# A change to a kernel

A Trainium2 kernel in Tile. Each change is traced through the code before it is run; then its result is given, and at the end why.

## The inputs

From the reference program:

~~~python
D_MODEL = 1024
BATCH = 1
SEQ = 1024
DEPTH = 2
GRID_W = 64
CTX_LEN = 256
HEAD_DIM = 64
D_CONV = 512
CONV_K = 31
NA_HEADS = 8
NA_MAX_ROWS = 8
NA_COLS = 16
WA_HEADS = 8
WA_KV_HEADS = 2
WA_WINDOW = 128
WA_BLOCK = 128
ROPE_BASE = 10000.0
EPS = 1e-6
D_NA = NA_HEADS * HEAD_DIM
D_WA = WA_HEADS * HEAD_DIM
D_WA_KV = WA_KV_HEADS * HEAD_DIM
SPLIT_SIZES = (2 * D_CONV, D_CONV, D_NA, D_NA, D_NA, D_NA, D_WA, D_WA_KV, D_WA_KV, D_WA, 3 * D_MODEL)
D_IN = sum(SPLIT_SIZES)
SPLIT_POINTS = tuple(int(v) for v in np.cumsum(SPLIT_SIZES)[:-1])
SPLIT_STARTS = (0,) + SPLIT_POINTS
kernel_name = 'hybrid_conv_natten_swa_prefix_dit_block'
_drawn_inputs = setup_inputs
def setup_inputs(seed: int = 0) -> dict:
    key = jax.random.key(seed)
    ks = jax.random.split(key, 24)
    L = DEPTH
    def nrm(k, shape, s):
        return jax.random.normal(k, shape, jnp.float32) * s
    return {
        'x': nrm(ks[0], (BATCH, SEQ, D_MODEL), 1.0),
        'c': nrm(ks[1], (BATCH, D_MODEL), 1.0),
        'ctx': nrm(ks[2], (BATCH, CTX_LEN, D_MODEL), 1.0),
        'c_ctx': nrm(ks[3], (D_MODEL,), 1.0),
        'norm_g': 1.0 + nrm(ks[4], (L, D_MODEL), 0.02),
        'w_ada': nrm(ks[5], (L, D_MODEL, 3 * D_MODEL), 0.5 * D_MODEL ** -0.5),
        'b_ada': nrm(ks[6], (L, 3 * D_MODEL), 0.02),
        'w_in': nrm(ks[7], (L, D_MODEL, D_IN), D_MODEL ** -0.5),
        'conv_w': nrm(ks[8], (L, CONV_K, D_CONV), CONV_K ** -0.5),
        'conv_b': nrm(ks[9], (L, D_CONV), 0.02),
        'cln_g': 1.0 + nrm(ks[10], (L, D_CONV), 0.02),
        'cln_b': nrm(ks[11], (L, D_CONV), 0.02),
        'w_proj_a': nrm(ks[12], (L, D_CONV, D_MODEL), D_CONV ** -0.5),
        'na_q_norm': 1.0 + nrm(ks[13], (L, HEAD_DIM), 0.02),
        'na_k_norm': 1.0 + nrm(ks[14], (L, HEAD_DIM), 0.02),
        'na_rpb': nrm(ks[15], (L, NA_HEADS, 2 * NA_MAX_ROWS - 1, 2 * NA_COLS - 1), 0.1),
        'w_proj_b': nrm(ks[16], (L, D_NA, D_MODEL), D_NA ** -0.5),
        'wa_q_norm': 1.0 + nrm(ks[17], (L, HEAD_DIM), 0.02),
        'wa_k_norm': 1.0 + nrm(ks[18], (L, HEAD_DIM), 0.02),
        'wa_sink': nrm(ks[19], (L, WA_HEADS), 1.0),
        'w_proj_c': nrm(ks[20], (L, D_WA, D_MODEL), D_WA ** -0.5),
        'w_o': nrm(ks[21], (L, D_MODEL, D_MODEL), D_MODEL ** -0.5),
    }
def setup_inputs(seed=0):
    import zlib
    import numpy as np
    out = dict(_drawn_inputs(seed))
    spreads = {}
    factors = {'ctx': 4.247,
     'norm_g': 8.0,
     'b_ada': 5.991,
     'conv_b': 8.0,
     'cln_g': 8.0,
     'cln_b': 8.0,
     'na_q_norm': 8.0,
     'na_k_norm': 8.0,
     'na_rpb': 8.0,
     'wa_q_norm': 8.0,
     'wa_k_norm': 8.0,
     'wa_sink': 8.0}
    for name, (base, spread) in spreads.items():
        noise = np.random.default_rng([zlib.crc32(name.encode()), seed]).standard_normal(out[name].shape)
        drawn = base * np.exp(spread * noise) if base else spread * noise
        out[name] = jnp.asarray(drawn.astype(out[name].dtype))
    for name, factor in factors.items():
        out[name] = (out[name] * factor).astype(out[name].dtype)
    return out
~~~

## The kernel

This version passes the check below. Parts that the changes do not touch are left out, as marked.

~~~python
from contextlib import ExitStack
import numpy as np
import concourse.bass as bass
import concourse.tile as tile
from concourse import mybir
from concourse._compat import with_exitstack
F32 = mybir.dt.float32
F32R = mybir.dt.float32r
I32 = mybir.dt.int32
AF = mybir.ActivationFunctionType
ALU = mybir.AluOpType
AX = mybir.AxisListType
PSUM = bass.MemoryType.PSUM
DRAM = bass.MemoryType.DRAM
L = 2
D = 1024
S = 1024
NC = 256
T = S + NC
EPS = 1e-6
# ... lines 21 to 27 stand in the diff
ORDER = ("u1", "u2", "u3", "u4", "g0", "u5", "g1", "g2", "g3")
WF = 4
RF = 2
WU = 8
RU = 5
CVA = 2
EARLY = 3
END_NS = 4000.0
TL = 2
SOLO = 4
KC = 8
UW = 384
UC = 320
TAPS = 31
CPAD = 15
VP = 8
GROUPS = ((0, 512), (512, 512), (1024, 256))
@with_exitstack
def hybrid_block_kernel(
    ctx: ExitStack,
    tc: tile.TileContext,
    xT, cc, w_ada, b_ada, norm_g, wU, wG, wF, wP, wO,
    conv_w, conv_b, cln_g, cln_b,
# ... lines 51 to 54 left out
):
    nc = tc.nc
    def f32(ap):
        return ap.bitcast(F32)
    const = ctx.enter_context(tc.tile_pool(name="const", bufs=1))
    hpool = ctx.enter_context(tc.tile_pool(name="hpool", bufs=1))
    ps_mm = ctx.enter_context(tc.tile_pool(name="ps_mm", bufs=2, space=PSUM))
    ps_s = ctx.enter_context(tc.tile_pool(name="ps_s", bufs=1, space=PSUM))
    ps_t = ctx.enter_context(tc.tile_pool(name="ps_t", bufs=1, space=PSUM))
    ps_pv = ctx.enter_context(tc.tile_pool(name="ps_pv", bufs=1, space=PSUM))
    ps_tr = ctx.enter_context(tc.tile_pool(name="ps_tr", bufs=1, space=PSUM))
    dram = ctx.enter_context(tc.tile_pool(name="dram", bufs=1, space=DRAM))
    c_t = const.tile([128, KC, 2], F32, name="c_t")
    nc.sync.dma_start(out=c_t, in_=cc)
    ident = const.tile([128, 128], F32, name="ident")
    nc.sync.dma_start(out=ident, in_=ident_in)
    ones = const.tile([128, 128], F32, name="ones")
    nc.vector.memset(ones, 1.0)
    sc_t = const.tile([128, KC, 2], F32, name="sc_t")
    nc.scalar.activation(sc_t, c_t, AF.Tanh, scale=0.5)
    nc.vector.tensor_scalar(sc_t, sc_t, 0.5, 0.5, ALU.mult, ALU.add)
    nc.vector.tensor_tensor(sc_t, sc_t, c_t, ALU.mult)
    small = ctx.enter_context(tc.tile_pool(name="small", bufs=1))
    sp = ctx.enter_context(tc.tile_pool(name="sp", bufs=1))
# ... lines 79 to 84 stand in the diff
    def dump(name, ap):
        if dbg is not None and name in dbg:
            nc.sync.dma_start(out=dbg[name], in_=ap)
    def rsqrt(pool, v, y, tag, bufs):
        shape = list(v.shape)
        a = pool.tile(shape, F32, tag=tag, bufs=bufs, name="rs_a")
        nc.vector.tensor_scalar(a.bitcast(I32), v.bitcast(I32), 1, None, ALU.logical_shift_right)
        nc.vector.tensor_scalar(y.bitcast(I32), a.bitcast(I32), -1, 0x5F3759DF - (1 << 31), ALU.mult, ALU.add)
        for _ in range(3):
            nc.vector.scalar_tensor_tensor(a, y, 0.5, v, ALU.mult, ALU.mult)
            nc.vector.tensor_tensor(a, a, y, ALU.mult)
            nc.vector.scalar_tensor_tensor(y, a, 1.5, y, ALU.subtract, ALU.mult)
    mods = []
    for l in range(L):
        m = const.tile([128, 24, 2], F32, name=f"mod{l}")
        mods.append(m)
    def load_layer_consts(l):
        t = {}
        def ld(nm, src, shape):
            t[nm] = const.tile(shape, F32, tag="lc_" + nm, bufs=2, name=f"lc_{nm}{l}")
            nc.sync.dma_start(out=t[nm], in_=src)
        ld("b_ada", b_ada[l], [128, 24])
        ld("norm_g", norm_g[l], [128, KC])
# ... lines 108 to 122 left out
    def ada_wide(l, lc, pool):
        src = w_ada[l].rearrange("(k p) n -> p k n", p=128)
        g = const.tile([128, KC, 2], F32, tag="gcol", name=f"gcol{l}")
        def turn(j0, row):
# ... lines 127 to 129 left out
            nc.vector.tensor_tensor(
                mods[l][:, j0:j0 + 2, :], pt[:, 0:4].rearrange("p (j c) -> p j c", c=2),
                lc["b_ada"][:, j0:j0 + 2, None].to_broadcast([128, 2, 2]), ALU.add,
            )
            if j0 >= 8:
                gain_cols(l, lc, g, j0 - 8, 2)
        last = None
        for q in range(4):
            for j0 in (2 * q, 8 + 2 * q):
                ps = mm_tile("ada_ps")
                for k0 in range(0, KC, 4):
                    w = pool.tile([128, 4, 256], F32, tag="ada", bufs=6, name="w_ada_t")
                    nc.sync.dma_start(out=w, in_=src[:, k0:k0 + 4, j0 * 128:j0 * 128 + 256])
                    for k in range(4):
                        nc.tensor.matmul(
                            ps[0:2, 0:256], lhsT=sc_t[:, k0 + k, :], rhs=w[:, k, :],
                            start=(k0 + k == 0), stop=(k0 + k == KC - 1)
                        )
                row = pool.tile([2, 256], F32, tag="ada_r", bufs=2, name="ada_row")
                nc.vector.tensor_copy(row, ps[0:2, 0:256])
                if last is not None:
                    turn(*last)
                last = (j0, row)
                yield g
        turn(*last)
    def ada_block(l, lc, j0, px):
        src = w_ada[l].rearrange("(k p) n -> p k n", p=128)
        ncol = 1 if l == L - 1 and j0 >= 16 else 2
        acc = px.tile([128, 544], F32, tag="cva", bufs=CVA, name="ada_acc")
        av = acc[:, 0:512].rearrange("p (c n) -> p c n", c=2)
        for k0 in range(0, KC, 2):
            if k0 % 4:
                w = px.tile([128, 544], F32, tag="ln_s", name="w_ada_s")
            else:
                w = px.tile([128, 544], F32, tag="cvr", name="w_ada_s")
            wv = w[:, 0:512].rearrange("p (k n) -> p k n", k=2)
            nc.sync.dma_start(out=wv, in_=src[:, k0:k0 + 2, j0 * 128:j0 * 128 + 256])
            for k in range(k0, k0 + 2):
                for c in range(ncol):
                    s = sc_t[:, k, c:c + 1]
                    if k == 0:
# ... lines 171 to 179 stand in the diff
                nc.tensor.matmul(
                    pt[:, 2 * j + c:2 * j + c + 1], lhsT=av[:, c, j * 128:(j + 1) * 128], rhs=ones[:, 0:1],
                    start=True, stop=True
                )
        nc.vector.tensor_tensor(
            mods[l][:, j0:j0 + 2, 0:ncol], pt[:, 0:4].rearrange("p (j c) -> p j c", c=2)[:, :, 0:ncol],
            lc["b_ada"][:, j0:j0 + 2, None].to_broadcast([128, 2, ncol]), ALU.add,
        )
    def gain_cols(l, lc, g, k0, nk):
        nc.vector.scalar_tensor_tensor(
            g[:, k0:k0 + nk], mods[l][:, 8 + k0:8 + k0 + nk, :], 1.0,
            lc["norm_g"][:, k0:k0 + nk, None].to_broadcast([128, nk, 2]), ALU.add, ALU.mult
        )
    def split_tiles(gi):
        n = GROUPS[gi][1]
        hh = hpool.tile([128, KC, n], F32R, tag=f"hh{gi}", name=f"hh{gi}")
        hl = hpool.tile([128, KC, n], F32R, tag=f"hl{gi}", name=f"hl{gi}")
        return hh, hl
    class Norm:
        def __init__(self, gi, pool):
            self.gi, self.pool, self.n = gi, pool, GROUPS[gi][1]
            self.acc = pool.tile([128, 544], F32, tag=("cva", "cvr")[gi % 2], bufs=(CVA, 1)[gi % 2], name="sqa")[:, 0:self.n]
        def add(self, x, k):
# ... lines 203 to 207 left out
            nc.vector.tensor_tensor(self.acc, self.acc, sq[:, 0:self.n], ALU.add)
        def steps(self, l, xt, g):
            n, gi, pool = self.n, self.gi, self.pool
            nb = n // 128
            ps = ps_tr.tile([128, 512], F32, tag="tr", name="ss_ps")
            for j in range(nb):
                nc.tensor.matmul(
                    ps[:, j:j + 1], lhsT=self.acc[:, j * 128:(j + 1) * 128], rhs=ones[:, 0:1], start=True, stop=True
                )
            v = small.tile([128, 4], F32, tag="nv", bufs=2, name="n_var")[:, 0:nb]
            r = small.tile([128, 4], F32, tag="nr", bufs=2, name="n_rstd")[:, 0:nb]
            nc.vector.tensor_scalar(v, ps[:, 0:nb], 1.0 / D, EPS, ALU.mult, ALU.add)
            rsqrt(small, v, r, "na", 2)
            dg = pool.tile([128, 512], F32, tag="t", bufs=3, name="diag")
            for j in range(nb):
                nc.gpsimd.tensor_scalar(dg[:, j * 128:(j + 1) * 128], ident, r[:, j:j + 1], 1.0, ALU.mult, ALU.mult)
            yield
            ps = ps_tr.tile([128, 512], F32, tag="tr", name="sr_ps")
            nc.tensor.matmul(ps[:, 0:n], lhsT=ones, rhs=dg[:, 0:n], start=True, stop=True)
            nc.scalar.activation(self.acc, ps[:, 0:n], AF.Copy)
# ... lines 228 to 231 left out
            for k in range(KC):
                nc.vector.tensor_tensor(xt[:, k, :], xt[:, k, :], self.acc, ALU.mult)
                nc.gpsimd.tensor_scalar(
                    xt[:, k, :], xt[:, k, :], g[:, k, ci:ci + 1], mods[l][:, k, ci:ci + 1], ALU.mult, ALU.add
# ... lines 236 to 239 left out
    def unit_weights(src, pa):
        n = src.shape[2]
        ws = []
        for k in range(KC):
# ... lines 244 to 248 left out
            ws.append(w)
        return ws
    def wa_rope(v, t, pool, tab):
# ... lines 252 to 258 left out
        for e in range(2):
# ... lines 260 to 263 left out
            nc.gpsimd.tensor_tensor(vv[:, :, e, 1], a1[:, :, 1], a2[:, :, 0], ALU.add)
    def project_unit(l, u, h, pa, st, ws=None):
# ... lines 266 to 268 left out
        if ws is None:
            ws = unit_weights(wU[l, u], pa)
            yield SWITCH_NS
        ss = sp.tile([128, 10, 5], F32, tag="ss", bufs=2, name="ss")
# ... lines 273 to 275 left out
        late = []
        def send():
            while late:
                dst, src = late.pop(0)
                nc.sync.dma_start(out=dst, in_=src)
        for t in range(10):
# ... lines 282 to 284 left out
            ps = ps_mm.tile([128, 512], F32, tag="mm", name="u_ps")
            c0 = 0 if full else (128 if na else 256)
            for k in range(KC):
                for i, (a, b) in enumerate(((hh, 0), (hh, 1), (hl, 0))):
                    nc.tensor.matmul(
                        ps[:, c0:UW], lhsT=a[:, k, off * 128:(off + 1) * 128], rhs=ws[k][:, b, c0:UW],
# ... lines 291 to 297 left out
            nc.scalar.activation(sq[:, c0:nqk], ps[:, c0:nqk], AF.Square)
            nc.vector.tensor_reduce(
                ss[:, t, h0:nh], sq[:, c0:nqk].rearrange("p (h d) -> p h d", d=64), AX.X, ALU.add
            )
            stg = pa.tile([128, UC], F32, tag="stg", bufs=2, name="stg")
            if na:
                nc.scalar.activation(stg[:, c0:nqk], ps[:, c0:nqk], AF.Copy)
            else:
                nc.vector.tensor_tensor(
                    stg[:, c0:nqk].rearrange("p (h d) -> p h d", d=64),
                    ps[:, c0:nqk].rearrange("p (h d) -> p h d", d=64), st["gain"][:, h0:5, :], ALU.mult
# ... lines 309 to 311 left out
            late.append((qk_d[l][u][t * 128:(t + 1) * 128, c0:nqk], stg[:, c0:nqk]))
            vt = pa.tile([128, 2, 2, 64], F32R, tag="vr", bufs=2, name="vr")
            nv = 2 if na else 1
            pv = ps[:, nqk:UW].rearrange("p (a d) -> p a d", d=64)
            nc.scalar.activation(vt[:, 0:nv, 0, :], pv, AF.Copy)
            nc.vector.tensor_tensor(vt[:, 0:nv, 1, :], pv, f32(vt[:, 0:nv, 0, :]), ALU.subtract)
            late.append((v_d[l][u][t * 128:(t + 1) * 128, :], f32(vt[:, 0:nv]).rearrange("p a b d -> p (a b d)")))
# ... lines 319 to 322 left out
        nc.vector.tensor_scalar(var[:, :, 0:nh], ss[:, :, 0:nh], 1.0 / 64, EPS, ALU.mult, ALU.add)
        rsqrt(sp, var[:, :, 0:nh], rstd[:, :, 0:nh], "nwt", 1)
        st[u] = rstd
    def transposed(src, gi, na):
        t0, nt = ((0, 4), (4, 4), (8, 2))[gi]
        ps = ps_tr.tile([128, 512], F32, tag="tr", name="t_ps")
        for j in range(nt):
            to = ps[:, j * 128:(j + 1) * 128]
            if na and gi < 2:
                to = ps.rearrange("p (b t r c) -> p t r b c", b=8, t=4, r=2)[:, j]
            nc.tensor.transpose(to, src[:, t0 + j, :], ident)
        return ps
    GT = ((0, 4), (4, 8), (8, 10))
    def ordered(na, gi, src, *dst):
        o, n = GROUPS[gi]
        if not na or gi == 2:
            return [src] + [d[:, o:o + n] for d in dst]
        return [src.rearrange("p (b x) -> p b x", b=8)] + [
            d[:, 0:S].rearrange("p (b g x) -> p b g x", b=8, g=2)[:, :, gi] for d in dst
        ]
    def build_head(l, st, u, pb, half, na, kload=None, qload=None, scale=None):
# ... lines 344 to 347 left out
        if kload:
# ... lines 349 to 351 left out
            kh = pb.tile([128, T], F32R, tag="kh", bufs=2, name="kh")
            kl = pb.tile([128, T], F32R, tag="kl", bufs=2, name="kl")
# ... lines 354 to 359 left out
            def turn_k(gi):
                o, n = GROUPS[gi]
                ps = transposed(nm, gi, na)
                func = AF.Copy if isinstance(scale, float) else AF.Identity
                ps, hi, lo = ordered(na, gi, ps[:, 0:n], kh, kl)
                nc.scalar.activation(hi, ps, func, scale=scale)
                nc.vector.scalar_tensor_tensor(lo, ps, scale, f32(hi), ALU.mult, ALU.subtract)
# ... lines 367 to 372 left out
        qt = pb.tile([128, T], F32R, tag="qst", bufs=2, name="qst")
# ... lines 374 to 381 left out
        def turn_q(gi):
            o, n = GROUPS[gi]
            ps, hi, lo = ordered(na, gi, transposed(nmq, gi, na)[64 * half:64 * half + 64, 0:n], qt[0:64], qt[64:128])
            nc.scalar.activation(hi, ps, AF.Copy)
            nc.vector.tensor_tensor(lo, ps, f32(hi), ALU.subtract)
        parts += [(norm_q, turn_q, gi) for gi in range(3 if l == 0 else 2)]
        yield
        for n, (norm, _, gi) in enumerate(parts):
# ... lines 390 to 394 left out
    def na_build(l, head, st, lc, pb, hs):
# ... lines 396 to 398 left out
        yield from build_head(
            l, st, u, pb, hd, True, (128 + hd * 64, 2 + hd), (0, 0) if hd == 0 else None, lc["kg"]
        )
        nc.sync.dma_start(out=f32(vc), in_=vsrc[S:T, :].rearrange("(t p) c -> p t c", p=128))
        hs.update(kk=st["k"], qt=st["q"], vc=vc, vsrc=vsrc)
    def na_tiles(l, head, lc, pb, hs, bias_t, mask_t):
        u, hd = head // 2, head % 2
        kk, qt, vc, vsrc = hs["kk"], hs["qt"], hs["vc"], hs["vsrc"]
        dst = act_d["b"][u][64 * hd:64 * hd + 64]
        v4 = vsrc[0:S, :].rearrange("(r c) e -> r c e", c=64)
        vl = {8 + c: vc[:, c, :] for c in range(2)}
        for n2 in range(5 if l == 0 else 4):
            if n2 < 4:
                to = dst[:, 0:S].rearrange("p (g n x) -> p g n x", g=2, n=4)[:, :, n2, :]
            else:
                to = dst[:, S:T].rearrange("p (g x) -> p g x", g=2)
# ... lines 415 to 430 left out
    def wa_build(l, head, st, lc, pb, hs):
        u, j = 4 + head // 4, head % 4
        yield from build_head(
# ... lines 434 to 436 left out
    def wa_tiles(l, head, st, lc, pb, hs, mask_t):
# ... lines 438 to 444 left out
        dst = act_d["c"][head // 2][64 * (head % 2):64 * (head % 2) + 64]
        sink = lc["sink"][:, head:head + 1]
# ... lines 447 to 467 left out
    class Tile:
        def __init__(self, qt, q0, kk, b0, w, bias, sink, vlist, pair, idx, pb, ctx_first=False):
            self.qt, self.q0, self.kk, self.b0, self.w, self.bias, self.sink = qt, q0, kk, b0, w, bias, sink
            self.vlist, self.pair, self.idx, self.pb = vlist, pair, idx, pb
            self.nch = w // 128 + 2
            self.ctx_first = ctx_first
        def scores(self):
            w, pb, k0 = self.w, self.pb, self.b0 * 128
# ... lines 476 to 480 left out
            if w:
                for i, kt in enumerate(self.kk):
                    nc.tensor.matmul(sp[:, wo:wo + w], lhsT=q, rhs=kt[:, k0:k0 + w], start=(i == 0), stop=(i == 1))
            for i, kt in enumerate(self.kk):
                nc.tensor.matmul(sp[:, cx:cx + 256], lhsT=q, rhs=kt[:, S:T], start=(i == 0), stop=(i == 1))
            n = w + 256
            self.p = pb.tile([128, 641], F32, tag="p", bufs=TL + 1, name="p")
            if self.sink is not None:
# ... lines 489 to 491 left out
            nc.vector.tensor_tensor_reduce(
                out=self.p[:, 0:n], in0=sp[:, o:o + n], in1=self.bias[:, 0:n], scale=1.0,
                scalar=NEG if sink is None else sink, op0=ALU.add, op1=ALU.max if sink is None else ALU.min, accum_out=m,
            )
            if sink is None:
# ... lines 497 to 500 left out
            nc.scalar.activation(
                self.p[:, 0:n], self.p[:, 0:n], AF.Exp, bias=m, scale=1.0 if sink is None else -1.0, accum_out=self.den
# ... lines 503 to 528 left out
    def combine(pv, dst, na, pb):
# ... lines 530 to 532 left out
        nc.vector.tensor_tensor(b, pv[:, :, 0, :], a, ALU.add)
# ... lines 534 to 540 left out
        nc.gpsimd.tensor_tensor(o, b, e, ALU.add)
        flush()
        unsent.append((dst, ob[0:64]))
    unsent = []
    def flush():
        while unsent:
            dst, src = unsent.pop()
# ... lines 548 to 551 left out
    def load_w(src, pw, eng=nc.gpsimd):
        n = src.shape[1]
        raw = pw.tile([128, 4, 128], F32, tag="rf", bufs=RF, name="rf")
        nc.sync.dma_start(out=raw[:, 0:n, :], in_=src)
        w = pw.tile([128, 2, 4, 128], F32R, tag="wf", bufs=WF, name="wf")
        nc.scalar.activation(w[:, 0, 0:n, :], raw[:, 0:n, :], AF.Copy)
        eng.tensor_tensor(w[:, 1, 0:n, :], raw[:, 0:n, :], f32(w[:, 0, 0:n, :]), ALU.subtract)
        return w
    def load_block(src, pw, eng=(nc.gpsimd, nc.gpsimd)):
        return chunks_of([load_w(src[:, 4 * i:4 * i + 4, :], pw, eng[i]) for i in range(2)])
    def run(gen):
        for _ in gen:
            pass
    class Fill:
        def __init__(self):
            self.items = []
            self.debt = 0.0
            self.done = set()
        def add(self, name, gen):
            self.items.append((name, gen))
        def pull(self, ns):
            self.debt += ns
            while self.debt > 0 and self.items:
                self.step()
            if not self.items:
                self.debt = 0.0
        def step(self):
            try:
                self.debt -= next(self.items[0][1])
            except StopIteration:
                self.done.add(self.items.pop(0)[0])
        def finish(self, name):
            while any(n == name for n, _ in self.items):
                self.step()
            self.debt = 0.0
    def product(w, kn, hx, n, ps):
        hh, hl = hx
        for k in range(kn):
            for i, (b, a) in enumerate(((0, hh), (0, hl), (1, hh))):
                nc.tensor.matmul(
                    ps[:, 0:n], lhsT=w(k, b), rhs=a[:, k, 0:n],
                    start=(k == 0 and i == 0), stop=(k == kn - 1 and i == 2),
                )
            if k < kn - 1:
                yield 3 * max(n / 2.4, 107)
    def chunks_of(ws):
        return lambda k, b: ws[k // 4][:, b, k % 4, :]
    def mm_tile(name):
        return ps_mm.tile([128, 512], F32, tag="mm", name=name)
    flip = [0]
    def s_tile(name):
        flip[0] ^= 1
        if flip[0]:
            return ps_s.tile([128, 1024], F32, tag="s", name=name)
        return ps_t.tile([128, 1024], F32, tag="t", name=name)
    def glu(l, c, h, pa, ngr):
        ws = unit_weights(wG[l, c], pa)
        yield SWITCH_NS
        for gi in range(ngr):
            o, n = GROUPS[gi]
            pg = mm_tile("glu_g")
            yield from product(lambda k, b: ws[k][:, b, 0:128], KC, h[gi], n, pg)
            yield 3 * max(n / 2.4, 107)
            pvv = mm_tile("glu_v")
            yield from product(lambda k, b: ws[k][:, b, 128:256], KC, h[gi], n, pvv)
            for i in range(0, n, 256):
                t = pa.tile([128, UC], F32, tag="stg", bufs=2, name="glu_t")[:, 0:256]
                nc.scalar.activation(t, pg[:, i:i + 256], AF.Tanh, scale=0.5)
                nc.vector.scalar_tensor_tensor(t, t, 1.0, pvv[:, i:i + 256], ALU.add, ALU.mult)
                nc.sync.dma_start(out=glu_d[c][:, o + i:o + i + 256], in_=t)
            yield 3 * max(n / 2.4, 107)
    def conv(l, gi, c, lc, px, turn):
        o, n = GROUPS[gi]
        lo, hi = (0, S) if gi < 2 else (S, T)
        a = px.tile([128, 544], F32, tag="cva", bufs=CVA, name="cv_in")
        s0, s1 = max(o - CPAD, lo), min(o + n + CPAD, hi)
        d0 = s0 - (o - CPAD)
        if d0:
            nc.vector.memset(a[:, 0:d0], 0.0)
# ... lines 631 to 637 stand in the diff
            r, a[:, 0:n], lc["conv_w"][:, c, 0:1], lc["conv_b"][:, c:c + 1], ALU.mult, ALU.add
        )
        odd = None
        for k in range(1, TAPS):
            tap = lc["conv_w"][:, c, k:k + 1]
            if k < SOLO or k % 2 != SOLO % 2:
                nc.vector.scalar_tensor_tensor(r, a[:, k:k + n], tap, r, ALU.mult, ALU.add)
            elif odd is None:
                odd = px.tile([128, 544], F32, tag=tags[1], bufs=1, name="cv_odd")[:, 0:n]
                nc.vector.tensor_scalar(odd, a[:, k:k + n], tap, None, ALU.mult)
            else:
# ... lines 649 to 655 stand in the diff
        xs = []
        for c in range(4):
            pool, tg, nb = ((px, "cv", 1), (px, "cva", CVA), (px, "cva", CVA), (px, "cvr", 1))[c]
# ... lines 659 to 670 stand in the diff
        for c in range(4):
            nc.vector.scalar_tensor_tensor(xs[c], ps[:, 0:n], -1.0 / 512, xs[c], ALU.mult, ALU.add)
            sq = acc if c == 0 else ps_pv.tile([128, 512], F32, tag="pv", name="ln_sq")[:, 0:n]
# ... lines 674 to 695 stand in the diff
        yield from product(w, KC, h[gi], n, ps)
# ... lines 697 to 703 stand in the diff
            a0 = a0.rearrange("p (r b c) -> p r b c", r=8, b=8)
# ... lines 705 to 711 stand in the diff
        for gi in range(ngr):
            n = GROUPS[gi][1]
            og.append((
                po.tile([128, 4, n], F32R, tag=f"ogh{gi}", name=f"ogh{gi}"),
                po.tile([128, 4, n], F32R, tag=f"ogl{gi}", name=f"ogl{gi}"),
# ... lines 717 to 758 stand in the diff
        for f in range(KC):
            w = load_block(wO[l, f], pw, (nc.gpsimd, nc.gpsimd if gi == 0 else nc.vector))
            xr = px.tile([128, 544], F32, tag="cv", bufs=1, name="xr")
            nc.sync.dma_start(out=xr[:, 0:n], in_=xsrc[f][:, o:o + n])
            ps = mm_tile("wo_ps")
            run(product(w, KC, ysp, n, ps))
            nc.vector.scalar_tensor_tensor(
                y[:, f, :], ps[:, 0:n], mods[l][:, 16 + f, ci:ci + 1], xr[:, 0:n], ALU.mult, ALU.add
            )
            dst = out if l == L - 1 else x1_d
            nc.sync.dma_start(out=dst[f][:, o:o + n], in_=y[:, f, :])
            if norm:
                norm.add(y[:, f, :], f)
            for _ in range(ns if f > 1 else 1):
                next(side, None)
    def sched():
        return tc.manual_schedule(engines={mybir.EngineType.PE})
    def attention(l, st, lc, pb, fill):
        need = {0: 0, 2: 1, 4: 2, 6: 3, 8: 4, 12: 5}
        info = [{} for _ in range(16)]
        mask_t = pb.tile([128, 896], F32, name="mask_t")
        nc.sync.dma_start(out=mask_t, in_=wa_mask)
# ... lines 781 to 783 left out
        def build(i):
            if i in need:
                fill.finish(f"u{need[i]}")
            if i < 8:
                return na_build(l, i, st, lc, pb, info[i])
            return wa_build(l, i - 8, st, lc, pb, info[i])
        first = build(0)
        next(first)
        fill.pull(FIRST_NS)
        for _ in first:
            fill.pull(1500.0)
        last = []
        for i in range(16):
            nxt = None
            tiles = na_tiles(l, i, lc, pb, info[i], bias_t, mask_t) if i < 8 else wa_tiles(l, i - 8, st, lc, pb, info[i], mask_t)
            for n, tile_ in enumerate(tiles):
                tile_.scores()
                f = FILL_NS[l] * (0.6 if tile_.w == 0 else 1.0)
                fill.pull(f * 0.5)
# ... lines 803 to 807 left out
                if nxt is not None and (n == LOAD_AT or n > BUILD_AT[l][i % 2]):
                    next(nxt, None)
                fill.pull(f * 0.5)
# ... lines 811 to 813 left out
            if nxt is not None:
                run(nxt)
# ... lines 816 to 820 left out
    def advance(gen, tiles):
        for _ in range(KC * tiles):
            next(gen)
    ctx.enter_context(sched())
# ... lines 825 to 831 left out
    def side_pool(l, nm, left):
        return tc.tile_pool(name=f"{nm}{l}", bufs=1, reuse_waits="tile", side="left" if left == (l == 0) else "right")
    lcg = load_layer_consts(0)
    lc = next(lcg)
    spa = ExitStack()
    pa = spa.enter_context(side_pool(0, "pa", True))
    with side_pool(0, "st", False) as st:
        xs = {gi: st.tile([128, KC, GROUPS[gi][1]], F32, name=f"x{gi}") for gi in range(3)}
        def load_x(gi, parts):
            o, n = GROUPS[gi]
# ... lines 842 to 845 left out
        for i, g in enumerate(ada_wide(0, lc, st)):
            if i == 0:
                load_x(0, 4)
            if i == 2:
                for k in range(KC):
                    norms[0].add(xs[0][:, k, :], k)
            if i == 3:
                step0 = norms[0].steps(0, xs[0], g)
            if i in (4, 5):
                next(step0)
            if i == 5:
                ws0 = unit_weights(wU[0, 0], pa)
        load_x(1, 2)
        load_x(2, 1)
        run(lcg)
        run(step0)
        unit0 = project_unit(0, 0, h, pa, state, ws0)
        for gi in (1, 2):
            if gi == 2:
                norms[2] = Norm(2, st)
            for k in range(KC):
                norms[gi].add(xs[gi][:, k, :], k)
            step = norms[gi].steps(0, xs[gi], g)
            advance(unit0, 2)
            next(step)
            advance(unit0, 1)
            run(step)
        run(unit0)
    for l in range(L):
# ... lines 875 to 910 stand in the diff
            for j in range(16, 24, 2):
                yield from ada_block(l, lc, j, px)
            if l + 1 < L:
                for j in range(0, 16, 2):
                    yield from ada_block(l + 1, lc_next, j, px)
        with side_pool(l, "pb", False) as pb:
            wa_tables(l, pb)
# ... lines 918 to 947 stand in the diff
            ysp[gi] = split_tiles(gi)
            for k in range(KC):
                nc.scalar.activation(ysp[gi][0][:, k, :], y[gi][:, k, :], AF.Copy, scale=0.25)
                nc.vector.scalar_tensor_tensor(
                    ysp[gi][1][:, k, :], y[gi][:, k, :], 0.25, f32(ysp[gi][0][:, k, :]), ALU.mult, ALU.subtract
                )
                yield
        run(split_y(0))
        xsrc = xT if l == 0 else x1_d
        if l + 1 == L:
            run(split_y(1))
            for gi in range(2):
                output_pass(l, gi, y[gi], ysp[gi], pw, px, xsrc)
            sw.close()
            return
        spa = ExitStack()
        pa = spa.enter_context(side_pool(l + 1, "pa", True))
        lc = lc_next
        g = const.tile([128, KC, 2], F32, tag="gcol", name=f"gcol{l + 1}")
        gain_cols(l + 1, lc, g, 0, KC)
        def splits():
            yield from split_y(1)
            yield from split_y(2)
        rest = splits()
        norms = {0: Norm(0, px), 1: Norm(1, px)}
        output_pass(l, 0, y[0], ysp[0], pw, px, xsrc, norms[0], rest, 2)
        run(rest)
        h = {}
        ws0 = unit_weights(wU[l + 1, 0], pa)
        step = norms[0].steps(l + 1, y[0], g)
        output_pass(l, 1, y[1], ysp[1], pw, px, xsrc, norms[1], step, 2)
        run(step)
        norms[2] = Norm(2, px)
        step = norms[1].steps(l + 1, y[1], g)
        output_pass(l, 2, y[2], ysp[2], pw, px, xsrc, norms[2], step, 2)
        run(step)
        unit0 = project_unit(l + 1, 0, h, pa, state, ws0)
        step = norms[2].steps(l + 1, y[2], g)
        advance(unit0, 1)
        next(step)
        advance(unit0, 1)
        run(step)
        run(unit0)
        sw.close()
_ORDER = [
    "xT", "cc", "w_ada", "b_ada", "norm_g", "wU", "wG", "wF", "wP", "wO", "conv_w", "conv_b", "cln_g", "cln_b",
    "na_gain", "wa_gain", "na_bias", "wa_sink", "wa_mask", "rope", "ident_in",
]
def _layout(inp):
# ... lines 997 to 999 left out
    xt = np.concatenate([a["x"][0], a["ctx"][0]], axis=0).T
    r["xT"] = xt.reshape(KC, 128, T)
    r["cc"] = np.stack([a["c"][0].reshape(KC, 128).T, a["c_ctx"].reshape(KC, 128).T], axis=-1)
# ... lines 1003 to 1008 left out
    for u in range(4):
        us.append(np.concatenate([w[:, :, b + u * 128:b + (u + 1) * 128] for b in (1536, 2048, 2560)], axis=-1))
    for g in range(2):
        us.append(np.concatenate([
# ... lines 1013 to 1020 left out
    r["wF"] = blocks.reshape(L, KC, 128, 36, 128).transpose(0, 3, 2, 1, 4)
    r["wP"] = np.stack([a["w_proj_a"], a["w_proj_b"], a["w_proj_c"]], axis=1).reshape(
# ... lines 1023 to 1044 left out
        at = (kr[None] - i[:, None] + 7) * 31 + kc[None] - j[:, None] + 15
        at = np.where(ok, at, 15 * 31)
# ... lines 1047 to 1055 left out
def kernel(**inputs):
    import concourse.bacc as bacc
    from concourse.bass_utils import run_bass_kernel_spmd
    arrays = _layout(inputs)
    nc = bacc.Bacc("TRN2", target_bir_lowering=False, num_devices=1)
    args = [
        nc.dram_tensor("in_" + n, arrays[n].shape, mybir.dt.from_np(arrays[n].dtype), kind="ExternalInput").ap()
        for n in _ORDER
    ]
    args.append(nc.dram_tensor("out_y", (KC, 128, S), F32, kind="ExternalOutput").ap())
# ... lines 1066 to 1068 left out
    y = np.asarray(res.results[0]["out_y"]).reshape(D, S)
    return np.ascontiguousarray(y.T)[None]
~~~

## The check

Each version is built for the chip and then run in the instruction-level simulator with its race detector on. The run must end, and the outputs must be finite and agree with the reference within bounds. A version can fail by a data race, a semaphore race, a deadlock, NaN or inf, wrong values, a read of memory that it has not written, or a refusal by the build. The simulator fills memory that was never written with NaN and refuses most reads of bytes that still belong to an earlier tile. Tile gives a tile its slot at its first write; tiles of one tag take their slots in the order in which the code first writes them, while other ready work may be reordered; a deadlock over slots is found when the kernel is built.

## Change 1, to the kernel above

~~~diff
--- before.py
+++ after.py
@@ -21,7 +21,7 @@
 NEG = -3.0e38
 FILL_NS = (1975.0, 2300.0)
 FIRST_NS = 8000.0
-PUMP = (9, 9)
+SHARE = (1.0, 0.7)
 LOAD_AT = 0
 SWITCH_NS = 0.0
 BUILD_AT = ((0, 1), (0, 1))
@@ -79,6 +79,7 @@
     x1_d = dram.tile([KC, 128, T], F32, name="x1_d")
     glu_d = dram.tile([4, 128, T], F32, name="glu_d")
     cv_d = dram.tile([4, 128, T], F32, name="cv_d")
+    mg_d = {br: dram.tile([KC, 128, T], F32, name=f"mg_{br}_d") for br in "abc"}
     act_d = {br: dram.tile([4, 128, T], F32, name=f"act_{br}_d") for br in "abc"}
     v_d = [[dram.tile([T, 256 if u < 4 else 128], F32, name=f"v_d{l}{u}") for u in range(6)] for l in range(L)]
     qk_d = [[dram.tile([T, 256 if u < 4 else UC], F32, name=f"qk_d{l}{u}") for u in range(6)] for l in range(L)]
@@ -171,9 +172,8 @@
                         nc.vector.tensor_scalar(av[:, c], wv[:, 0], s, None, ALU.mult)
                     else:
                         nc.vector.scalar_tensor_tensor(av[:, c], wv[:, k - k0], s, av[:, c], ALU.mult, ALU.add)
-            if k0 % 4:
-                yield
-        yield
+            yield 2 * ncol * 490.0
+        yield 0.0
         pt = ps_tr.tile([128, 512], F32, tag="tr", name="ada_sum")
         for j in range(2):
             for c in range(ncol):
@@ -631,7 +631,7 @@
         if d0 + s1 - s0 < n + 2 * CPAD:
             nc.vector.memset(a[:, d0 + s1 - s0:n + 2 * CPAD], 0.0)
         nc.sync.dma_start(out=a[:, d0:d0 + s1 - s0], in_=glu_d[c][:, s0:s1])
-        yield
+        yield 0.0
         tags = ("cvr", "ln_s") if turn else ("ln_s", "cvr")
         r = px.tile([128, 544], F32, tag=tags[0], bufs=1, name="cv_out")[:, 0:n]
         nc.vector.tensor_scalar(
@@ -649,7 +649,7 @@
                 nc.vector.scalar_tensor_tensor(odd, a[:, k:k + n], tap, odd, ALU.mult, ALU.add)
             if k == TAPS - 1 and odd is not None:
                 nc.vector.tensor_tensor(r, r, odd, ALU.add)
-            yield
+            yield n / 0.96 + 220
         nc.sync.dma_start(out=cv_d[c][:, o:o + n], in_=r)
     def conv_norm(l, gi, lc, pw, px):
         o, n = GROUPS[gi]
@@ -659,12 +659,13 @@
             a = pool.tile([128, 544], F32, tag=tg, bufs=nb, name="ln_in")
             nc.sync.dma_start(out=a[:, 0:n], in_=cv_d[c][:, o:o + n])
             xs.append(a[:, 0:n])
-        yield
+        step = n / 0.96 + 160
+        yield 0.0
         acc = px.tile([128, 544], F32, tag="ln_s", bufs=1, name="ln_s")[:, 0:n]
         nc.vector.tensor_tensor(acc, xs[0], xs[1], ALU.add)
         for c in (2, 3):
             nc.vector.tensor_tensor(acc, acc, xs[c], ALU.add)
-        yield
+        yield 3 * step
         ps = ps_tr.tile([128, 512], F32, tag="tr", name="ln_ps")
         nc.tensor.matmul(ps[:, 0:n], lhsT=ones, rhs=acc, start=True, stop=True)
         acc = px.tile([128, 544], F32, tag="ln_s", bufs=1, name="ln_q")[:, 0:n]
@@ -674,22 +675,24 @@
             nc.scalar.activation(sq, xs[c], AF.Square)
             if c > 0:
                 nc.vector.tensor_tensor(acc, acc, sq, ALU.add)
-        yield
+            yield 2 * step
         v = ps_pv.tile([128, 512], F32, tag="pv", name="ln_ps2")[:, 0:n]
         nc.tensor.matmul(v, lhsT=ones, rhs=acc, start=True, stop=True)
         nc.vector.tensor_scalar(v, v, 0.25 / 512, EPS, ALU.mult, ALU.add)
         rsqrt(ps_tr, v, acc, "tr", 1)
+        yield 12 * step
         for c in range(4):
             nc.vector.tensor_tensor(xs[c], xs[c], acc, ALU.mult)
             nc.scalar.activation(
                 xs[c], xs[c], AF.Identity, scale=lc["cln_g"][:, c:c + 1], bias=lc["cln_b"][:, c:c + 1]
             )
+            yield step
         t = px.tile([128, 544], F32, tag="ln_s", bufs=1, name="ln_t")[:, 0:n]
         for c in range(4):
             nc.scalar.activation(t, xs[c], AF.Tanh)
             nc.vector.scalar_tensor_tensor(xs[c], t, 1.0, xs[c], ALU.add, ALU.mult)
             nc.sync.dma_start(out=act_d["a"][c][:, o:o + n], in_=xs[c])
-        yield
+            yield step
     def gate(w, h, gi, t):
         n = GROUPS[gi][1]
         ps = mm_tile("gt_ps")
@@ -697,7 +700,7 @@
         nc.scalar.activation(t, ps[:, 0:n], AF.Tanh, scale=0.5)
         nc.vector.scalar_tensor_tensor(t, t, 1.0, ps[:, 0:n], ALU.add, ALU.mult)
         yield 3 * max(n / 2.4, 107)
-    def gated(br, c, gi, t, ov, og, side=iter(())):
+    def gated(br, c, gi, t, ov, og):
         o, n = GROUPS[gi]
         a0, a1 = t, ov[:, 0:n]
         if br == "b" and gi < 2:
@@ -705,7 +708,6 @@
             a1 = a1.rearrange("p (b r c) -> p r b c", b=8, r=8)
         nc.gpsimd.tensor_tensor(a0, a0, a1, ALU.mult)
         nc.scalar.activation(og[gi][0][:, c, :], t, AF.Copy)
-        next(side, None)
         nc.gpsimd.tensor_tensor(og[gi][1][:, c, :], t, f32(og[gi][0][:, c, :]), ALU.subtract)
     def gated_tiles(po, ngr):
         og = []
@@ -717,42 +719,80 @@
             ))
         return og
     I0 = {"a": 0, "b": 4, "c": 8}
-    def branch(l, br, h, pw, px, og, y, first, ngr, side, done=0, pre=()):
-        j0 = {"a": 12, "b": 20, "c": 28}[br]
+    J0 = {"a": 12, "b": 20, "c": 28}
+    class Pace:
+        def __init__(self, gen, share):
+            self.gen, self.share, self.credit = gen, share, 0.0
+        def pull(self, ns):
+            self.credit += ns * self.share
+            while self.credit > 0:
+                cost = next(self.gen, None)
+                if cost is None:
+                    self.credit = -1e12
+                else:
+                    self.credit -= cost
+        def finish(self):
+            run(self.gen)
+    def along(gen, side):
+        for ns in gen:
+            side.pull(ns)
+    def merge_gates(l, h, pw, ngr, merges):
+        def load():
+            if merges.todo:
+                br, f = merges.todo.pop(0)
+                merges.ready.append((br, f, load_block(wF[l, J0[br] + f], pw)))
+        while len(merges.ready) < 2:
+            load()
+        yield END_NS
+        flip = 0
+        while merges.ready:
+            br, f, w = merges.ready.pop(0)
+            for gi in range(ngr):
+                o, n = GROUPS[gi]
+                flip ^= 1
+                ps = s_tile("mg_ps") if merges.wide and flip else mm_tile("mg_ps")
+                yield from product(w, KC, h[gi], n, ps)
+                t = pw.tile([128, 512], F32, tag="t", bufs=3, name="mg_t")
+                nc.scalar.activation(t[:, 0:n], ps[:, 0:n], AF.Tanh, scale=0.5)
+                nc.scalar.dma_start(out=mg_d[br][f][:, o:o + n], in_=t[:, 0:n])
+                merges.done += gi == ngr - 1
+                yield 3 * max(n / 2.4, 107)
+            load()
+    class Merges:
+        def __init__(self):
+            self.todo = [(br, f) for br in "bca" for f in range(KC)]
+            self.ready, self.wide, self.done = [], False, 0
+    def branch(l, br, h, pw, px, og, y, first, ngr, side):
         pi = "abc".index(br)
-        for c in range(done, 4):
-            w = pre[c - done] if c - done < len(pre) else load_block(wF[l, I0[br] + c], pw)
+        ws = [load_block(wF[l, I0[br]], pw)]
+        for c in range(4):
+            w = ws.pop(0)
+            if c < 3:
+                ws.append(load_block(wF[l, I0[br] + c + 1], pw))
             for gi in range(ngr):
                 o, n = GROUPS[gi]
                 ov = px.tile([128, 544], F32, tag="cv", bufs=1, name="ov")
                 nc.sync.dma_start(out=ov[:, 0:n], in_=act_d[br][c][:, o:o + n])
                 t = pw.tile([128, 512], F32, tag="t", bufs=3, name="gt_t")[:, 0:n]
-                run(gate(w, h, gi, t))
-                gated(br, c, gi, t, ov, og, side)
-        def merge(f, gi, t, wp):
-            n = GROUPS[gi][1]
-            pp = s_tile("pp_ps")
-            run(product(wp, 4, og[gi], n, pp))
-            if first:
-                nc.vector.scalar_tensor_tensor(y[gi][:, f, :], t[:, 0:n], 1.0, pp[:, 0:n], ALU.add, ALU.mult)
-            else:
-                nc.vector.scalar_tensor_tensor(t[:, 0:n], t[:, 0:n], 1.0, pp[:, 0:n], ALU.add, ALU.mult)
-                nc.gpsimd.tensor_tensor(y[gi][:, f, :], y[gi][:, f, :], t[:, 0:n], ALU.add)
-            next(side, None)
-        late = None
+                along(gate(w, h, gi, t), side)
+                gated(br, c, gi, t, ov, og)
+        wps = [chunks_of([load_w(wP[l, pi, f], pw)]) for f in range(2)]
         for f in range(KC):
-            wg = load_block(wF[l, j0 + f], pw)
-            wp = chunks_of([load_w(wP[l, pi, f], pw)])
+            wp = wps.pop(0)
+            if f + 2 < KC:
+                wps.append(chunks_of([load_w(wP[l, pi, f + 2], pw)]))
             for gi in range(ngr):
-                pg = mm_tile("mg_ps")
-                n = GROUPS[gi][1]
-                run(product(wg, KC, h[gi], n, pg))
-                t = pw.tile([128, 512], F32, tag="t", bufs=3, name="mg_t")
-                nc.scalar.activation(t[:, 0:n], pg[:, 0:n], AF.Tanh, scale=0.5)
-                if late is not None:
-                    merge(*late)
-                late = (f, gi, t, wp)
-        merge(*late)
+                o, n = GROUPS[gi]
+                t = pw.tile([128, 512], F32, tag="t", bufs=3, name="mg_in")
+                nc.sync.dma_start(out=t[:, 0:n], in_=mg_d[br][f][:, o:o + n])
+                pp = s_tile("pp_ps")
+                along(product(wp, 4, og[gi], n, pp), side)
+                side.pull(3 * max(n / 2.4, 107))
+                if first:
+                    nc.vector.scalar_tensor_tensor(y[gi][:, f, :], t[:, 0:n], 1.0, pp[:, 0:n], ALU.add, ALU.mult)
+                else:
+                    nc.vector.scalar_tensor_tensor(t[:, 0:n], t[:, 0:n], 1.0, pp[:, 0:n], ALU.add, ALU.mult)
+                    nc.gpsimd.tensor_tensor(y[gi][:, f, :], y[gi][:, f, :], t[:, 0:n], ALU.add)
     def output_pass(l, gi, y, ysp, pw, px, xsrc, norm=None, side=iter(()), ns=0):
         o, n = GROUPS[gi]
         ci = 1 if gi == 2 else 0
@@ -875,36 +915,22 @@
         ngr = 3 if l == 0 else 2
         pools = {}
         sw = ExitStack()
-        se = ExitStack()
         fill = Fill()
+        merges = Merges()
         def end_fill():
             spa.close()
             pools["pw"] = sw.enter_context(side_pool(l, "pw", True))
-            pools["pg"] = se.enter_context(side_pool(l, "pg", True))
-            pre = [load_block(wF[l, 4 + c], pools["pw"]) for c in range(2)]
-            yield END_NS
-            pools["gates"] = []
-            for c in range(EARLY):
-                t = pools["pg"].tile([128, T if l == 0 else S], F32, name=f"early{c}")
-                pools["gates"].append(t)
-                w = pre.pop(0)
-                for gi in range(ngr):
-                    o, n = GROUPS[gi]
-                    yield from gate(w, h, gi, t[:, o:o + n])
-                if c < 2:
-                    pre.append(load_block(wF[l, 6 + c], pools["pw"]))
-            pools["pre"] = pre
+            pools["mg"] = merge_gates(l, h, pools["pw"], ngr, merges)
+            while merges.done < EARLY:
+                yield next(pools["mg"])
         for nm in ORDER:
             i = int(nm[1])
             fill.add(nm, project_unit(l, i, h, pa, state) if nm[0] == "u" else glu(l, i, h, pa, ngr))
         fill.add("end", end_fill())
         def side_norm():
-            taps = (t for c in range(4) for gi in range(ngr) for t in conv(l, gi, c, lc, px, (c * ngr + gi) % 2))
-            for i, _ in enumerate(taps):
-                if i % PUMP[l] == PUMP[l] - 1:
-                    yield
+            for i in range(4 * ngr):
+                yield from conv(l, i % ngr, i // ngr, lc, px, i % 2)
             for gi in range(ngr):
-                yield
                 yield from conv_norm(l, gi, lc, pw, px)
         def side_ada():
             yield from norming
@@ -918,30 +944,25 @@
             attention(l, state, lc, pb, fill)
             fill.finish("end")
         pw = pools["pw"]
-        spo = ExitStack()
-        po = spo.enter_context(side_pool(l, "po", False))
-        og = gated_tiles(po, ngr)
-        for c in range(EARLY):
-            for gi in range(ngr):
-                o, n = GROUPS[gi]
-                ov = pw.tile([128, 512], F32, tag="t", bufs=3, name="ov")
-                nc.sync.dma_start(out=ov[:, 0:n], in_=act_d["b"][c][:, o:o + n])
-                gated("b", c, gi, pools["gates"][c][:, o:o + n], ov, og)
-        se.close()
+        merges.wide = True
         px = sw.enter_context(side_pool(l, "px", True))
-        py = sw.enter_context(side_pool(l, "py", True))
-        y = {gi: py.tile([128, KC, GROUPS[gi][1]], F32, name=f"y{gi}") for gi in range(ngr)}
         norming = side_norm()
         if l + 1 < L:
             lcg = load_layer_consts(l + 1)
             lc_next = next(lcg)
             run(lcg)
-        ada = side_ada()
-        branch(l, "b", h, pw, px, og, y, True, ngr, norming, EARLY, pools["pre"])
-        branch(l, "c", h, pw, px, gated_tiles(po, ngr), y, False, ngr, norming)
-        run(norming)
-        branch(l, "a", h, pw, px, gated_tiles(po, ngr), y, False, ngr, ada)
-        run(ada)
+        side = Pace(side_ada(), SHARE[0])
+        along(pools["mg"], side)
+        side.share = SHARE[1]
+        spo = ExitStack()
+        po = spo.enter_context(side_pool(l, "po", False))
+        py = sw.enter_context(side_pool(l, "py", True))
+        y = {gi: py.tile([128, KC, GROUPS[gi][1]], F32, name=f"y{gi}") for gi in range(ngr)}
+        for br in "bca":
+            if br == "a":
+                run(norming)
+            branch(l, br, h, pw, px, gated_tiles(po, ngr), y, br == "b", ngr, side)
+        side.finish()
         spo.close()
         ysp = {}
         def split_y(gi):
~~~

### Trace

1. The diff, in order.
- `PUMP` becomes `SHARE = (1.0, 0.7)`. `mg_d` adds three DRAM tensors `[KC,128,T]`.
- `ada_block`, `conv` and `conv_norm` now yield costs. `conv_norm` has more yields; its px tags are cv (1 slot), cva, cvr and ln_s, and its PSUM tags are tr and pv.
- `gated` loses its `side` argument and its `next(side, None)`.
- `Pace`, `along`, `merge_gates` and `Merges` are new. They use pw tags rf, wf and t, PSUM tags mm, s and t, and an ACT-queue store to `mg_d`.
- `branch` runs its gates and products through `along`, and reads merge gates back from `mg_d`.
- `end_fill` drops pool pg and starts `merge_gates`. `side_norm` is flattened. At the end of the layer, mg is drained beside the side work, and then the branches run.

2. `mg_d`: is every element written before it is read? `merges.todo` holds 24 pairs. `load()` refills after each pair, and `while merges.ready` drains the rest. `along(pools["mg"], side)` exhausts the generator before any `branch` reads `mg_d[br][f]`. Each pair covers `ngr` groups, the same groups that the branch reads. Closed.

3. wf slots in `merge_gates`: two ready blocks take 2 x 2 = 4 = `WF` slots. The next `load()` stands after the products of the popped block, so its two slots are freed by matmuls earlier in PE order. No cycle there. In `branch`, `ws` holds one block while `w` holds another, again 4. The `wps` loads use 1 slot each, at most 3 at once.

4. Can `run(norming)` collide with `side_ada`, which is suspended in `yield from norming`? Neither generator is executing at that point, so draining it directly is legal, and `side_ada` then sees StopIteration and goes on to `ada_block`. The printed side generators yield numbers only, so None in `Pace.pull` means exhaustion.

5. `side_norm` order: i = 0..11 gives gi = i % 3 and c = i // 3 with turn i % 2, the old sequence. Every `cv_d` write precedes `conv_norm` in the code.

6. The slot shared by the side work and the branch: `ov = px.tile([128, 544], F32, tag="cv", bufs=1, name="ov")` in `branch`, and `(px, "cv", 1)` for `xs[0]` in `conv_norm`. Formerly `run(gate(w, h, gi, t))` contained no side step. The side advanced inside `gated` only after the Pool multiply that reads `ov`, and in `merge`. Now `along(gate(w, h, gi, t), side)` advances it between the matmuls of a gate, after the load of `ov` and before its read. Question: can `conv_norm` claim cv and emit its matmul inside one gate? Only the counts can tell.

7. Costs in layer 0, `ngr` = 3.
- `conv` yields 0 and then 30 x (n/0.96 + 220): 22600 for n=512, 14600 for n=256. Four channels: 4 x (45200 + 14600) = 239200.
- `conv_norm` yields 0 + 3 + 4x2 + 12 + 4 + 4 = 31 steps. A step is 693.33 for n=512, so 21493.3 per group. For n=256 a step is 426.67.
- Cost before the first segment of `conv_norm` for gi=2: 239200 + 42986.7 = 282186.7.

8. Supply in layer 0.
- A 512 group yields 8 x 640 = 5120, and the 256 group yields 8 x 321 = 2568. A block yields 12808.
- `end_fill` consumes exactly `EARLY` = 3 blocks, since `done` rises just before the last yield of a block. The other 21 give 268968 at share 1.0.
- Branch "b" then adds 0.7 per ns. The gi=2 segment starts when 268968 + 0.7b > 282186.7, that is b > 18884.

9. Where b = 18884 falls: chunk c=0 ends at 12808, and c=1, gi=0 ends at 17928. The gate c=1, gi=1 covers 17928 to 23048. After its second yield b = 19208, so `conv_norm(gi=2)` begins there. It emits the load of `xs[0]` into tag cv, yields 0.0, and goes on at once to the DVE adds `nc.vector.tensor_tensor(acc, xs[0], xs[1], ALU.add)`, then yields 3 x 426.67 = 1280. Its next segment needs 0.7b > 14498.7, or b > 20712. The fifth yield of the same gate gives b = 21128. There `nc.tensor.matmul(ps[:, 0:n], lhsT=ones, rhs=acc, ...)` (`ln_ps`) is emitted. The gate's matmuls for k = 5, 6, 7 come later in the code.

10. Could the earlier group have met this first? At the start of the branch, `conv_norm(gi=1)` has been pulled 268968 - 260693 = 8275. That is past 3 + 8 steps (7627), so both its matmuls are already emitted. Its tail has only DVE, ACT and DMA work, which can be scheduled while the DMA for `ov` lacks a slot. No cycle from gi=1.

11. The dependencies for gi=2. PE runs under `manual_schedule(engines={mybir.EngineType.PE})`, so its order is the code's.
- `ln_ps` needs `acc`, and `acc` needs `xs[0]`.
- `xs[0]` needs the single cv slot. Slots of a tag go in code order, and `ov` of c=1, gi=1 was written earlier in the code.
- `ov` is released only after `nc.gpsimd.tensor_tensor(a0, a0, a1, ALU.mult)` in `gated`, which needs `t`.
- `t` needs `nc.scalar.activation(t, ps[:, 0:n], AF.Tanh, scale=0.5)`, which reads the gate's `ps` after the k=7 matmul.
- The k=7 matmul stands behind `ln_ps` on PE. The circle is closed.

12. Does anything open it? The tag has `bufs=1` at both sites, and DVE or ACT reordering cannot move a PE instruction. A different PSUM slot does not help either, since the wait is on SBUF. The Trainium skill states that matmuls start and complete in program order, so the chip would not pass the gate's matmuls over `ln_ps` either.

13. Remaining places: the ACT store of `t` reads a tile just written by the same engine, which Tile orders. `s_tile` is used by `merge_gates` only after attention, when `wide` is set. `ada_block` uses cva, cvr and ln_s but never cv, so it cannot form this circle.

14. Weighing: the circle follows from fixed costs and fixed PE order in layer 0, on every schedule, and slots are resolved at build time. Numeric faults would need a finished build, and none was found. The forecast is a deadlock over the cv slot, reported while the kernel is built.

Verdict before the run: it deadlocks (chance of passing: 4 in 100).

### Result

The version deadlocked.

~~~text
DeadlockException: Deadlock detected!
Tile ss_18308 (needed by I-18310, InstMemset from kernel.py::275) is waiting for a slot of tag 'ss' (without tag= or offset=, a tile's tag is its name) of pool 'sp' (bufs=2); all of that tag's slots are held by ss_17058, ss_17548.
Tile wf_13026 (needed by I-13027, InstActivation from kernel.py::557) is waiting for a slot of tag 'wf' (without tag= or offset=, a tile's tag is its name) of pool 'pw0' (bufs=4); all of that tag's slots are held by wf_12743, wf_12748, wf_12856, wf_12861.
Tile rf_13291 (needed by I-13292, InstDMACopy from kernel.py::555) is waiting for a slot of tag 'rf' (without tag= or offset=, a tile's tag is its name) of pool 'pw0' (bufs=2); all of that tag's slots are held by rf_13024, rf_13029.
Tile w_ada_s_13144 (needed by I-13145, InstDMACopy from kernel.py::167) is waiting for a slot of tag 'cvr' of pool 'px0' (bufs=1); all of that tag's slots are held by ln_in_12930.
Tile ln_in_12924 (needed by I-12925, InstDMACopy from kernel.py::660) is waiting for a slot of tag 'cv' of pool 'px0' (bufs=1); all of that tag's slots are held by ov_12914.
If the tiles on a line above must be live at the same time, raise bufs= for their tag or give some of them another tag.
  line 1087, in kernel: with tile.TileContext(nc) as tc:
~~~

## Trying a fix

Steps 6, 9 and 11 found this circle. The message's ln_in_12924 waits for tag 'cv' of 'px0', held by ov_12914. The full 'cvr', 'wf', 'rf' and 'ss' slots follow behind. The operand `ov` must leave the side work's only cv slot without adding SBUF.

~~~diff
--- before.py
+++ after.py
@@ -772,5 +772,5 @@
             for gi in range(ngr):
                 o, n = GROUPS[gi]
-                ov = px.tile([128, 544], F32, tag="cv", bufs=1, name="ov")
+                ov = pw.tile([128, 512], F32, tag="t", bufs=3, name="ov")
                 nc.sync.dma_start(out=ov[:, 0:n], in_=act_d[br][c][:, o:o + n])
                 t = pw.tile([128, 512], F32, tag="t", bufs=3, name="gt_t")[:, 0:n]
~~~

`ov` now rotates through three pw `t` slots that no side generator uses. A gate holds two, `ov` and `gt_t`; the next claims wait only on ACT and Pool work of earlier gates, while `mg_in` follows in code order. No gate matmul waits for a t slot, so `ln_ps` can no longer block its own input. No pool grows. The remaining risk is a numeric, space or later slot fault that the deadlock hid. Chance of passing: 85 in 100.

The patched version passed the check.

The pass confirms that moving `ov` off cv opens the circle; no chip ran the patched version. It cures the fault by ending the sharing, keeps the side work between gate matmuls, and gives up some depth in the three `t` slots. `xr` in `output_pass` keeps cv; its printed side steps claim none.

"must leave": a second cv slot is another way, where SBUF has room. "wait only on ACT and Pool work": stores of `mg_t` and DVE reads of `mg_in` can also hold slots. "No gate matmul waits for a t slot": one does indirectly, through an mm slot freed after an earlier gate's `t` is written.

## Why change 1 failed

The rule, from the stated Tile behaviour and the code: where PE's order is fixed, a slot's holder must not depend on PE work emitted after a matmul that needs that slot. The original kernel also shared cv at `bufs=1`, but `run(gate(w, h, gi, t))` contained no side step, and `next(side, None)` in `gated` came after the read of `ov`.

On a chip. The build stops while the instructions are being ordered, so no program exists and nothing reaches a chip.

The trace in hindsight. Step 11 decided it, on the counts of steps 7 to 9, which hold when recounted. The printed ids agree: between ov_12914 and ln_in_12924 there is room for the `ov` load, the `t` and `ps` tiles and six matmuls, which is two k trips. The held wf blocks and the refused wf_13026 also fit a stop in chunk c=1. Step 13's view that `ada_block` cannot form this circle fits w_ada_s_13144, which waits on ln_in_12930. The failing run settles whether the builder could order around the shared slot: it could not. The pass of the patched version shows that the check finds no second fault once `ov` is moved.

To carry over. When side work is newly interleaved inside a matmul chain whose engine order is fixed, list each tag whose slots can all be held across the chain. Check that no matmul emitted from the side work needs a slot of that tag before the matmuls that let a holder go.
